# A change to a kernel

A Trainium2 kernel in raw Bass. Each change is traced through the code before it is run; then its result is given, and at the end why.

## The inputs

From the reference program:

~~~python
D_MODEL = 1024
BATCH = 1
SEQ = 256
DEPTH = 2
D_MIX = D_MODEL
SSM_WIDTH = D_MIX // 2
SSM_CH = 16
SSM_GROUPS = SSM_WIDTH // SSM_CH
SSM_STATE = 64
GM_WIDTH = D_MIX - SSM_WIDTH
GM_HEADS = 4
GM_HEAD_DIM = GM_WIDTH // GM_HEADS
GM_CHUNK = 128
D_FF = ((8 * D_MODEL // 3 + 127) // 128) * 128
IN_COLS = SSM_WIDTH + 2 * GM_WIDTH
EPS = 1e-6
DT_MIN = 1e-3
DT_MAX = 1e-1
kernel_name = "hybrid_s5_gmlp_macaron"
_drawn_inputs = setup_inputs
def setup_inputs(seed: int = 0) -> dict:
    key = jax.random.key(seed)
    ks = jax.random.split(key, 26)
    f32 = jnp.float32
    nrm = lambda k, shape, scale: scale * jax.random.normal(k, shape, f32)
    gain = lambda k, shape: 1.0 + 0.05 * jax.random.normal(k, shape, f32)
    n_idx = jnp.arange(SSM_STATE, dtype=f32)
    return {
        "x": jax.random.normal(ks[0], (BATCH, SEQ, D_MODEL), f32),
        "norm_ffn1": gain(ks[1], (DEPTH, D_MODEL)),
        "ffn1_w_in": nrm(ks[2], (DEPTH, D_MODEL, 2 * D_FF), D_MODEL ** -0.5),
        "ffn1_w_out": nrm(ks[3], (DEPTH, D_FF, D_MODEL), D_FF ** -0.5),
        "norm_mix": gain(ks[4], (DEPTH, D_MODEL)),
        "mix_w_in": nrm(ks[5], (DEPTH, D_MODEL, IN_COLS), D_MODEL ** -0.5),
        "ssm_a_re": -0.5 + nrm(ks[6], (DEPTH, SSM_GROUPS, SSM_STATE), 0.01),
        "ssm_a_im": math.pi * n_idx + nrm(ks[7], (DEPTH, SSM_GROUPS, SSM_STATE), 0.01),
        "ssm_log_dt": jax.random.uniform(ks[8], (DEPTH, SSM_GROUPS), f32,
                                         math.log(DT_MIN), math.log(DT_MAX)),
        "ssm_b_re": nrm(ks[9], (DEPTH, SSM_GROUPS, SSM_STATE, SSM_CH), (2 * SSM_CH) ** -0.5),
        "ssm_b_im": nrm(ks[10], (DEPTH, SSM_GROUPS, SSM_STATE, SSM_CH), (2 * SSM_CH) ** -0.5),
        "ssm_c_re": nrm(ks[11], (DEPTH, SSM_GROUPS, SSM_CH, SSM_STATE), (2 * SSM_STATE) ** -0.5),
        "ssm_c_im": nrm(ks[12], (DEPTH, SSM_GROUPS, SSM_CH, SSM_STATE), (2 * SSM_STATE) ** -0.5),
        "ssm_d": nrm(ks[13], (DEPTH, SSM_GROUPS, SSM_CH), 1.0),
        "ssm_glu_w": nrm(ks[14], (DEPTH, SSM_GROUPS, SSM_CH, 2 * SSM_CH), SSM_CH ** -0.5),
        "ssm_glu_b": nrm(ks[15], (DEPTH, SSM_GROUPS, 2 * SSM_CH), 0.02),
        "gm_v_gain": gain(ks[16], (DEPTH, GM_WIDTH)),
        "gm_w_s": nrm(ks[17], (DEPTH, GM_HEADS, GM_CHUNK, GM_CHUNK), 0.5 * GM_CHUNK ** -0.5),
        "gm_b_s": 1.0 + nrm(ks[18], (DEPTH, GM_HEADS, GM_CHUNK), 0.1),
        "gain_ssm_out": gain(ks[19], (DEPTH, SSM_WIDTH)),
        "gain_gm_out": gain(ks[20], (DEPTH, GM_WIDTH)),
        "mix_w_out": nrm(ks[21], (DEPTH, D_MIX, D_MODEL), D_MIX ** -0.5),
        "norm_ffn2": gain(ks[22], (DEPTH, D_MODEL)),
        "ffn2_w_in": nrm(ks[23], (DEPTH, D_MODEL, 2 * D_FF), D_MODEL ** -0.5),
        "ffn2_w_out": nrm(ks[24], (DEPTH, D_FF, D_MODEL), D_FF ** -0.5),
        "norm_final": gain(ks[25], (D_MODEL,)),
    }
def setup_inputs(seed=0):
    import zlib
    import numpy as np
    out = dict(_drawn_inputs(seed))
    spreads = {}
    factors = {'ssm_a_re': 200.0,
     'ssm_glu_b': 2.83,
     'gm_v_gain': 5.142,
     'norm_ffn2': 2.919,
     'ssm_a_im': 26.688,
     'ssm_log_dt': 26.976,
     'ssm_b_re': 35.792,
     'ssm_b_im': 36.144,
     'ssm_c_re': 36.472,
     'ssm_c_im': 36.96}
    for name, (base, spread) in spreads.items():
        noise = np.random.default_rng([zlib.crc32(name.encode()), seed]).standard_normal(out[name].shape)
        drawn = base * np.exp(spread * noise) if base else spread * noise
        out[name] = __import__('jax').numpy.asarray(drawn.astype(out[name].dtype))
    for name, factor in factors.items():
        out[name] = (out[name] * factor).astype(out[name].dtype)
    return out
~~~

## The kernel

This version passes the check below. Parts that the changes do not touch are left out, as marked.

~~~python
import math
from contextlib import ExitStack
import numpy as np
import concourse.bass as bass
from concourse import mybir
F32 = mybir.dt.float32
F32R = mybir.dt.float32r
I32 = mybir.dt.int32
ALU = mybir.AluOpType
ACT = mybir.ActivationFunctionType
AXX = mybir.AxisListType.X
DEPTH, L, D, P = 2, 256, 1024, 128
FF = 2816
KT = D // P
FT = FF // P
NB = KT // 2
G, CH, ST = 32, 16, 64
NQ = G // 2
T = 4
NC = L // T
HEADS = 4
EPS = 1e-6
RAW, RING = 3, 3
FFN_CH = FT + FT // 2
MIX0 = FFN_CH
FFN2 = MIX0 + 10
CHUNKS = FFN2 + FFN_CH
HALVES = 2 * CHUNKS
# ... lines 29 to 34 stand in the diff
    return l * HALVES + h + 1 + RING
def slot_free_count(l, h):
    first = {0: 2, 1: 3, 2: 1}
    return l * HALVES + (first[h] if h in first else h - RING + 1 + RING)
def raw_free_count(l, c):
    first = {0: 6, 1: 2, 2: 4}
    return l * HALVES + (first[c] if c in first else 2 * c + 2)
def build(nc, a, out):
    stack = ExitStack()
    with stack:
        def sb(name, shape, dt=F32):
            return stack.enter_context(nc.sbuf_tensor(name, shape, dt))
        def sem(name):
            return stack.enter_context(nc.semaphore(name))
# ... lines 49 to 51 left out
        gw = sb("gw", [P, NQ, 2, P])
        u_blk = sb("u_blk", [P, NQ, 2, 32])
        t1 = sb("t1", [P, NQ, NC])
        t2 = sb("t2", [P, NQ, NC])
        t3 = sb("t3", [P, NQ, NC])
        ug = sb("ug", [P, 2, 512])
        vg = sb("vg", [P, 2, 512])
        vn = sb("vn", [P, 2, 512])
# ... lines 60 to 64 left out
        h_re = sb("h_re", [P, NQ, NC + 1])
        h_im = sb("h_im", [P, NQ, NC + 1])
        pad = sb("pad", [P, (10240 - 8 * NQ * (NC + 1)) // 4])
        raw = sb("raw", [P, RAW, 2048])
        w_hi = sb("w_hi", [P, RING, 1024], F32R)
        w_lo = sb("w_lo", [P, RING, 1024], F32R)
        x = sb("x", [P, KT, L])
        x_hi = sb("x_hi", [P, KT, L], F32R)
        x_lo = sb("x_lo", [P, KT, L], F32R)
# ... lines 74 to 76 left out
        cosn = sb("cosn", [P, NQ, NC])
        sinn = sb("sinn", [P, NQ, NC])
        decay = sb("decay", [P, NQ, NC])
        gw_c = sb("gw_c", [32, NQ, 2, 32])
        ws_raw = sb("ws_raw", [P, HEADS, P])
        ws_p = sb("ws_p", [P, HEADS, P])
        ws_t = ws_raw
        vgain = sb("vgain", [P, 512])
        vg_row = sb("vg_row", [1, 512])
        ident = sb("ident", [P, P])
# ... lines 87 to 94 stand in the diff
        hid = up_s
        xs2 = sb("xs2", [P, 3, L])
# ... lines 97 to 118 left out
        vms = sb("vms", [P, 8])
        vrs = sb("vrs", [P, 8])
# ... lines 121 to 123 left out
        bank = [stack.enter_context(nc.psum_tensor(f"bank{i}", [P, 512], F32)) for i in range(4)]
        acc = stack.enter_context(nc.psum_tensor("acc", [P, NB, 512], F32))
# ... lines 126 to 129 left out
        x_full, gain_full = sem("x_full"), sem("gain_full")
        stored = sem("stored")
        hi_done, lo_done, half_done = sem("hi_done"), sem("lo_done"), sem("half_done")
        gu_read, gate_done, silu_done = sem("gu_read"), sem("gate_done"), sem("silu_done")
        hid_done, hhi_done, hlo_done = sem("hid_done"), sem("hhi_done"), sem("hlo_done")
        acc_done, x_done = sem("acc_done"), sem("x_done")
        xhi_done, xlo_done = sem("xhi_done"), sem("xlo_done")
        sqa_done, diag_done, row_done, rb_done = sem("sqa_done"), sem("diag_done"), sem("row_done"), sem("rb_done")
        sq_done, ssq_done, ms_done, rstd_done = sem("sq_done"), sem("ssq_done"), sem("ms_done"), sem("rstd_done")
        const_done, zero_done, gain_t, gain_done = sem("const_done"), sem("zero_done"), sem("gain_t"), sem("gain_done")
        gain_cp = sem("gain_cp")
        pool_chain = sem("pool_chain")
        pe_held, pool_held, sp_held, act_held = sem("pe_held"), sem("pool_held"), sem("sp_held"), sem("act_held")
        small_done, w1_done, prep_mm, prep_ev = sem("small_done"), sem("w1_done"), sem("prep_mm"), sem("prep_ev")
        msb_done, ktw_done, tables_done, gw_done = sem("msb_done"), sem("ktw_done"), sem("tables_done"), sem("gw_done")
        ku_done = sem("ku_done")
        zs_done, u_done, e_done, rot_done, turn_done = sem("zs_done"), sem("u_done"), sem("e_done"), sem("rot_done"), sem("turn_done")
        scan_done, un_done, state_done = sem("scan_done"), sem("un_done"), sem("state_done")
        v_done, vsq_done, vss_done, vms_done, vrs_done, vn_done = (
            sem("v_done"), sem("vsq_done"), sem("vss_done"), sem("vms_done"), sem("vrs_done"), sem("vn_done"))
        ug_done, s_done, gm_done = sem("ug_done"), sem("s_done"), sem("gm_done")
        y_done, yg_done, z_done, zb_done, tanh_done, o_done, yt_done = (
            sem("y_done"), sem("yg_done"), sem("z_done"), sem("zb_done"), sem("tanh_done"), sem("o_done"), sem("yt_done"))
        oss_done, oms_done, ors_done, on_done, yT_done = (
            sem("oss_done"), sem("oms_done"), sem("ors_done"), sem("on_done"), sem("yT_done"))
# ... lines 155 to 160 stand in the diff
        def x_fin(k):
            return (t1, t2)[k // 4][:].rearrange("p q n -> p (q n)")[:, (k % 4) * L:(k % 4) * L + L]
        def spread(ap, n):
            return ap.unsqueeze(2).broadcast_to([ap.shape[0], ap.shape[1], n])
        block = stack.enter_context(nc.Block())
        @block.sync
        def _(sp):
# ... lines 168 to 181 left out
            def load_down(l, c, it, w_out, k2):
                src = w_out[l, bass.ds(k2 * 2 * P, 2 * P), :].rearrange("(t p) m -> p t m", p=P)
                load(l, c, it, src, lambda r: r.rearrange("p (t m) -> p t m", t=2))
            def load_ffn(l, c0, w_in, w_out):
# ... lines 186 to 195 left out
                with sp.Fori(0, 3) as it:
                    for k in range(3):
                        load_down(l, c0 + FT + 2 + k, it, w_out, it * 3 + 2 + k)
# ... lines 199 to 205 stand in the diff
                small(sraw[:, 2:34], a["ssm_d"][l].rearrange("(q g) c -> q (g c)", g=2))
# ... lines 207 to 241 left out
            sp.wait_ge(stored, 2 * T * 16)
        @block.tensor
        def _(pe):
            mm = nc.tensor.matmul
            def split_ready(l, h, it=0):
                pe.wait_ge(lo_done, l * HALVES + h + 1 + 6 + it * 6)
            def three(o, hi_a, lo_a, hi_b, lo_b, first, last):
# ... lines 249 to 268 stand in the diff
                for m in range(KT):
                    w = slice(m * P, m * P + P)
# ... lines 271 to 315 left out
            def prep_group(l, it, g):
# ... lines 317 to 324 left out
                for q in range(4):
                    for r in range(2):
                        ins = mm(bank[2][:, q * 32:(q + 1) * 32],
                                 w1[:, r, q].rearrange("p s g c -> p (s g c)"),
                                 cw[:, r, bass.ds(n * 4 + q, 1), 0, :, :].rearrange("p q g c -> p (q g c)"),
                                 start=r == 0, stop=r == 1)
# ... lines 331 to 338 stand in the diff
                    prep_small(l)
                up_chunk(l, c0 + 3, 0, ffn_i, 3)
# ... lines 341 to 367 left out
            def in_half(l, k, half, banks):
# ... lines 369 to 371 left out
                for k2 in range(2):
                    kt = (k % 2) * 4 + half * 2 + k2
                    if k < 2:
                        pe.wait_ge(xlo_done, l * 32 + 8 + kt + 1)
                    w = slice(k2 * 512, k2 * 512 + 512)
                    for hh in range(2):
                        t = slice(hh * P, hh * P + P)
                        last = three(bank[banks[hh]][:, :], x_hi[:, kt, t], x_lo[:, kt, t],
                                     w_hi[:, s, w], w_lo[:, s, w], kt == 0, kt == KT - 1)
                last.then_inc(half_done, 1)
# ... lines 382 to 388 stand in the diff
                    for h in range(2):
# ... lines 390 to 392 left out
                if b < NB - 1:
# ... lines 394 to 402 stand in the diff
                in_chunk(l, 0, (0, 1))
# ... lines 404 to 415 left out
                in_half(l, 2, 1, (2, 3))
# ... lines 417 to 422 stand in the diff
                for q in range(NQ):
                    o = bank[q // 8][:, (q % 8) * NC:(q % 8 + 1) * NC]
# ... lines 425 to 428 left out
                    ins = mm(o, cw[:, 1, q, 1:T + 1].rearrange("p j g c -> p (j g c)"), h_im[:, q, 0:NC],
# ... lines 430 to 440 stand in the diff
                            for h in range(2):
# ... lines 442 to 473 stand in the diff
            norm_sum(DEPTH * 12 + 4)
            pe.wait_ge(fin_x, KT)
            for h in range(2):
                for k in range(KT):
                    src = x_fin(k)[:, h * P:h * P + P]
# ... lines 479 to 481 left out
        def _(act):
            A = nc.scalar.activation
            def split_half(l, h, it=0):
                c = h // 2
                s = c % RAW
                if h % 2 == 0:
                    act.wait_ge(raw_full[s], (l * RAW_USES[s] + c // RAW + 1 + it) * 32)
                act.wait_ge(half_done, slot_free_count(l, h) + it * 6)
                A(w_hi[:, h % RING, :], raw[:, s, (h % 2) * 1024:(h % 2) * 1024 + 1024],
                  ACT.Copy).then_inc(hi_done, 1)
            def split(l, c, it=0):
                split_half(l, 2 * c, it)
                split_half(l, 2 * c + 1, it)
# ... lines 495 to 510 left out
            def hidden(l, ffn_i, f, it=None):
                n = l * 2 * FT + ffn_i * FT + f + 1 + (0 if it is None else it * 3)
                act.wait_ge(gate_done, n)
                A(gate_s[:, :], gate_s[:, :], ACT.Silu).then_inc(silu_done, 1)
                act.wait_ge(hid_done, n)
                if it is None:
                    dst = h_hi[:, f, :]
                else:
                    dst = h_hi[:, bass.ds(it * 3 + f, 1), :].rearrange("p a c -> p (a c)")
                A(dst, hid[:, :], ACT.Copy).then_inc(hhi_done, 1)
# ... lines 521 to 523 left out
            def prep_group(l, it, g):
# ... lines 525 to 527 left out
                act.sem_inc(act_held, 1)
                for k in range(2):
# ... lines 530 to 545 stand in the diff
                    A(cd[:, 0, 0].rearrange("p q c -> p (q c)"), bank[3][:, 0:256], ACT.Copy)
                    A(cd[:, 0, 1].rearrange("p q c -> p (q c)"), bank[3][:, 256:512], ACT.Copy,
# ... lines 548 to 567 stand in the diff
                        prep_group(l, it, 0)
# ... lines 569 to 571 left out
                        prep_group(l, it, 1)
# ... lines 573 to 592 stand in the diff
                norm_in(l, 1, MIX0 + 1)
                split(l, MIX0 + 2)
                act.wait_ge(rstd_done, l * 3 + 2)
                act.wait_ge(half_done, half_count(l, 2 * MIX0 + 3))
                for h in range(2):
                    A(zs(h), bank[h][:, :], ACT.Copy, scale=rstd_c[:, h:h + 1]).then_inc(zs_done, 1)
# ... lines 599 to 607 left out
                act.wait_ge(half_done, half_count(l, 2 * MIX0 + 11))
                for h in range(2):
                    A(ug[:, h, :], bank[h][:, :], ACT.Gelu_apprx_tanh, scale=rstd_c[:, h:h + 1]).then_inc(ug_done, 1)
                def row_sums(src, n):
# ... lines 612 to 628 stand in the diff
                split(l, MIX0 + 8)
                split(l, MIX0 + 9)
# ... lines 631 to 633 left out
            for b in range(NB):
                act.wait_ge(x_done, DEPTH * 12 + b + 1)
                if b > 1:
                    act.wait_ge(sq_done, DEPTH * 12 + b - 1)
                A(xsq[b % 2][:, :], x[:, 2 * b:2 * b + 2, :].rearrange("p k c -> p (k c)"),
                  ACT.Square).then_inc(sqa_done, 1)
# ... lines 640 to 652 stand in the diff
                    ALU.mult, ALU.subtract).then_inc(xlo_done, 1)
            def residual(l, b, accs, last_half, scale):
                if b < NB - 1:
                    dve.wait_ge(acc_done, l * ACCS + accs + b + 1)
                else:
                    dve.wait_ge(half_done, half_count(l, last_half))
# ... lines 659 to 674 left out
            def hidden(l, ffn_i, c0, f, it=None):
                step = 0 if it is None else it
                n = l * 2 * FT + ffn_i * FT + f + 1 + step * 3
                dve.wait_ge(half_done, half_count(l, 2 * (c0 + f) + 1) + step * 6)
                if f == 0:
                    dve.wait_ge(rb_done, l * 2 + ffn_i + 1)
                o = bank[f % 3]
                TT(gate_s[:, :], o[:, 0:L], rstd[:, :], ALU.mult).then_inc(gate_done, 1)
                dve.wait_ge(hlo_done, n)
                TT(up_s[:, :], o[:, L:2 * L], rstd[:, :], ALU.mult).then_inc(gu_read, 1)
                dve.wait_ge(silu_done, n)
                dve.wait_ge(gu_read, n + 3)
                TT(hid[:, :], gate_s[:, :], up_s[:, :], ALU.mult).then_inc(hid_done, 1)
                dve.wait_ge(hhi_done, n)
                if it is None:
                    hi, lo = h_hi[:, f, :], h_lo[:, f, :]
                else:
                    r = bass.ds(it * 3 + f, 1)
                    hi, lo = (t[:, r, :].rearrange("p a c -> p (a c)") for t in (h_hi, h_lo))
                TT(lo, hid[:, :], hi.bitcast(F32), ALU.subtract).then_inc(hlo_done, 1)
            def ffn(l, ffn_i, c0):
# ... lines 696 to 712 stand in the diff
                for k in range(2):
                    split(l, c0 + 30 + k)
                if ffn_i == 0:
                    dve.wait_ge(msb_done, l + 1)
# ... lines 717 to 722 left out
            dve.sem_inc(lo_done, 6)
            dve.sem_inc(hlo_done, 1)
            dve.sem_inc(gu_read, 3)
            nc.vector.memset(x[:, :, :], 0.0).then_inc(zero_done, 1)
# ... lines 727 to 734 stand in the diff
                split(l, MIX0)
                residual_norm(l, 1, ACC_FFN, 2 * MIX0 - 1, 0.5)
# ... lines 737 to 745 left out
                dve.wait_ge(tables_done, l + 1)
                dve.wait_ge(ku_done, l + 1)
                TT(t1[:, :, :], e_re, cosn[:, :, :], ALU.mult).then_inc(rot_done, 1)
# ... lines 749 to 755 stand in the diff
                                             0.0, ALU.mult, ALU.add).then_inc(scan_done, 1)
                dve.wait_ge(turn_done, l * 2 + 2)
# ... lines 758 to 776 stand in the diff
                    for i in range(HEADS):
# ... lines 778 to 783 stand in the diff
                for i in range(HEADS):
                    w = slice(i * P, i * P + P)
                    STT(vg[:, :, w], bank[2 + i // 2][:, (i % 2) * L:(i % 2) * L + L].rearrange("p (h d) -> p h d", h=2),
                        sv[:, 96 + i:97 + i], ug[:, :, w], ALU.add, ALU.mult).then_inc(gm_done, 1)
# ... lines 788 to 794 left out
                def out_split(first, n):
                    for i in range(4):
                        k = first + i
                        src = turned[n][i // 2][:, (i % 2) * L:(i % 2) * L + L]
                        g = gain[:, 24 + k:25 + k]
                        dve.wait_ge(yT_done, l * 4 + 2 * n + i // 2 + 1)
                        TS(x_hi[:, k, :], src, g, None, ALU.mult).then_inc(yh_done, 1)
# ... lines 802 to 815 stand in the diff
                    q = slice(8 * hf, 8 * hf + 8)
                    STT(t3[:, q, :], t2[:, q, :], 1.0, t3[:, q, :], ALU.add, ALU.mult).then_inc(o_done, 1)
                dve.wait_ge(o_done, l * 2 + 2)
# ... lines 819 to 828 stand in the diff
                ffn(l, 1, FFN2)
            for b in range(NB):
# ... lines 831 to 837 stand in the diff
            for h in range(2):
# ... lines 839 to 843 left out
        def _(pool):
            steps = [0]
            def link(ins):
                steps[0] += 1
                ins.then_inc(pool_chain, 1)
                pool.wait_ge(pool_chain, steps[0])
# ... lines 850 to 857 left out
            def copy(o, i):
                link(nc.gpsimd.tensor_copy(o, i))
            def inv_sqrt(o, m, done):
                n = neg_half[:, 0:1]
                ins = nc.gpsimd.tensor_tensor(o, m, n.broadcast_to([P, m.shape[1]]), ALU.pow)
                ins.then_inc(done, 1)
            def squares(l, n):
                for b in range(NB):
                    pool.wait_ge(sqa_done, l * 12 + 4 * n + b + 1)
                    lo, hi = xsq[b % 2][:, 0:L], xsq[b % 2][:, L:2 * L]
                    if b == 0:
                        ins = nc.gpsimd.tensor_tensor(xs2[:, 0, :], lo, hi, ALU.add)
                    else:
                        tt(xs2[:, 1, :], lo, hi, ALU.add)
                        ins = nc.gpsimd.tensor_tensor(xs2[:, 0, :], xs2[:, 0, :], xs2[:, 1, :], ALU.add)
# ... lines 873 to 882 left out
            def S(i, n=1):
                return sc[:, i:i + n, :].rearrange("p i q -> p (i q)")
# ... lines 885 to 890 left out
            def exp(o, arg):
# ... lines 892 to 899 left out
                horner(p, r, [1 / 5040, 1 / 720, 1 / 120, 1 / 24, 1 / 6, 0.5, 1.0, 1.0])
# ... lines 901 to 914 stand in the diff
            for t in (w1, cw, kt_w):
                v = t[:].rearrange(("p a b c d e -> p (a b c d e)" if len(t.shape) == 6 else "p a b c -> p (a b c)"))
                link(nc.gpsimd.memset(v, 0.0))
            restart()
            with pool.Fori(0, DEPTH) as l:
# ... lines 920 to 998 left out
                for i in range(T + 1):
# ... lines 1000 to 1002 left out
                    for g2 in range(2):
                        rows = slice(ST * g2, ST * g2 + ST)
# ... lines 1005 to 1013 left out
                cmul4 = [four(cr), four(ci)]
# ... lines 1015 to 1027 stand in the diff
                        n *= 2
                        if n < NC:
# ... lines 1030 to 1037 stand in the diff
                        pool.sem_inc(pool_held, 1)
                    for g2 in range(2):
                        rows = slice(ST * g2, ST * g2 + ST)
                        dst = w1[rows, :, :, :, g2, :].rearrange("p r q s c -> p (r q s) c")
                        ins = nc.gpsimd.tensor_copy(dst, bp[rows, i].rearrange("p r q s c -> p (r q s) c"))
                        if g2:
                            ins.then_inc(w1_done, 1)
                            pool.wait_ge(w1_done, l * 4 + i + 1)
                            pool.sem_inc(pool_held, 1)
# ... lines 1047 to 1053 stand in the diff
                   spread(sv[96:128, 48:64], 32), ALU.mult)
# ... lines 1055 to 1083 stand in the diff
                squares(l, 2)
                pool.wait_ge(ms_done, l * 3 + 3)
# ... lines 1086 to 1088 left out
            pool.wait_ge(ms_done, DEPTH * 3 + 1)
# ... lines 1090 to 1103 left out
~~~

## The check

Each version is built for the chip and then run in the instruction-level simulator with its race detector on. The run must end, and the outputs must be finite and agree with the reference within bounds. A version can fail by a data race, a semaphore race, a deadlock, NaN or inf, wrong values, a read of memory that it has not written, or a refusal by the build. The simulator fills memory that was never written with NaN and refuses most reads of bytes that still belong to an earlier tile.

## Change 1, to the kernel above

~~~diff
--- before.py
+++ after.py
@@ -29,6 +29,9 @@
 RAW_USES = [len([c for c in range(CHUNKS) if c % RAW == s]) for s in range(RAW)]
 ACCS = 3 * (2 * FT + 8)
 ACC_FFN, ACC_MIX = 3 * FT, 3 * FT + 3 * 8
+GAIN_FIN = 3 * KT * DEPTH
+GAIN_OUT = GAIN_FIN + KT
+GAINS = GAIN_OUT + 2 * 4 * DEPTH
 PREP = 8
 LOADS = 22
 def half_count(l, h):
@@ -87,8 +90,8 @@
         ones = sb("ones", [P, P])
         neg_half = sb("neg_half", [P, 1])
         neg_one = sb("neg_one", [P, 1])
-        gain_rows = ws_p[0:DEPTH * 32 + 8, 0, :]
-        gains = sb("gains", [P, DEPTH * 32 + 8])
+        gain_rows = ws_p[0:GAINS, 0, :]
+        gains = sb("gains", [P, GAINS])
         gain = sb("gain", [P, 32])
         gate_s = sb("gate_s", [P, L])
         up_s = sb("up_s", [P, L])
@@ -155,6 +158,7 @@
         fin_x, fin_t, fin_y = sem("fin_x"), sem("fin_t"), sem("fin_y")
         yh_done = sem("yh_done")
         turned = ((acc[:, 0, :], acc[:, 1, :]), (bank[2][:, :], bank[3][:, :]))
+        z_bank = ((bank[2], bank[3]), (bank[0], bank[1]))
         fin_banks = ((bank[0][:, :], bank[1][:, :]), (acc[:, 0, :], acc[:, 1, :]))
         def zs(h):
             return (t1, t2)[h][:].rearrange("p q n -> p (q n)")[:, 0:512]
@@ -199,7 +203,7 @@
             def small(dst, src):
                 sp.dma_start(dst, src).then_inc(small_full, 16)
             def load_small(l):
-                sp.wait_ge(const_done, 1)
+                sp.wait_ge(const_done, 2)
                 small(spk[:, 0, :], a["ssm_a_re"][l].rearrange("(q g) p -> q (g p)", g=2))
                 small(spk[:, 1, :], a["ssm_a_im"][l].rearrange("(q g) p -> q (g p)", g=2))
                 small(sraw[:, 0:2], a["ssm_log_dt"][l].rearrange("(q g) -> q g", g=2))
@@ -249,20 +253,23 @@
                 mm(o, hi_a, hi_b, start=first, stop=False)
                 mm(o, hi_a, lo_b, start=False, stop=False)
                 return mm(o, lo_a, hi_b, start=False, stop=last)
+            def up_half(l, c, it, ffn_i, f, half):
+                if half == 0:
+                    pe.wait_ge(gu_read, l * 2 * FT + ffn_i * FT + max(f + 1, 3) + it * 3)
+                o = bank[f % 3]
+                h = 2 * c + half
+                s = h % RING
+                split_ready(l, h, it)
+                for k in range(KT):
+                    if c in (0, FFN2) and half == 0:
+                        pe.wait_ge(xlo_done, l * 32 + (24 if c else 0) + k + 1)
+                    w = slice(k * P, k * P + P)
+                    last = three(o[:, half * L:half * L + L], w_hi[:, s, w], w_lo[:, s, w],
+                                 x_hi[:, k, :], x_lo[:, k, :], k == 0, k == KT - 1)
+                last.then_inc(half_done, 1)
             def up_chunk(l, c, it, ffn_i, f):
-                pe.wait_ge(gu_read, l * 2 * FT + ffn_i * FT + max(f + 1, 3) + it * 3)
-                o = bank[f % 3]
                 for half in range(2):
-                    h = 2 * c + half
-                    s = h % RING
-                    split_ready(l, h, it)
-                    for k in range(KT):
-                        if c in (0, FFN2) and half == 0:
-                            pe.wait_ge(xlo_done, l * 32 + (24 if c else 0) + k + 1)
-                        w = slice(k * P, k * P + P)
-                        last = three(o[:, half * L:half * L + L], w_hi[:, s, w], w_lo[:, s, w],
-                                     x_hi[:, k, :], x_lo[:, k, :], k == 0, k == KT - 1)
-                    last.then_inc(half_done, 1)
+                    up_half(l, c, it, ffn_i, f, half)
             def down_half(l, h, it, hi_b, lo_b, first, last):
                 s = h % RING
                 split_ready(l, h, it)
@@ -331,8 +338,9 @@
                 ins.then_inc(prep_mm, 1)
             def ffn(l, ffn_i, c0):
                 up_chunk(l, c0, 0, ffn_i, 0)
+                up_half(l, c0 + 1, 0, ffn_i, 1, 0)
                 norm_sum(l * 12 + 8 * ffn_i + 4)
-                up_chunk(l, c0 + 1, 0, ffn_i, 1)
+                up_half(l, c0 + 1, 0, ffn_i, 1, 1)
                 norm_row(l, ffn_i)
                 up_chunk(l, c0 + 2, 0, ffn_i, 2)
                 if ffn_i == 0:
@@ -382,7 +390,9 @@
             def in_chunk(l, k, banks):
                 for half in range(2):
                     in_half(l, k, half, banks)
-            pe.wait_ge(const_done, 2)
+            pe.wait_ge(const_done, 1)
+            pe.wait_ge(gain_full, 16 * 6)
+            nc.tensor.transpose(bank[3][:, 0:GAINS], gain_rows[:, :], ident[0:GAINS, 0:GAINS]).then_inc(gain_t, 1)
             pe.wait_ge(x_full, 16 * 2 * T)
             for b in range(NB):
                 for k in range(2):
@@ -394,9 +404,7 @@
                     ins.then_inc(acc_done, 1)
                 else:
                     ins.then_inc(half_done, RING)
-            pe.wait_ge(gain_full, 16 * (5 * DEPTH + 1))
-            nr = DEPTH * 32 + 8
-            nc.tensor.transpose(bank[3][:, 0:nr], gain_rows[:, :], ident[0:nr, 0:nr]).then_inc(gain_t, 1)
+            pe.wait_ge(const_done, 2)
             pe.wait_ge(gain_done, 1)
             with pe.Fori(0, DEPTH) as l:
                 ffn(l, 0, 0)
@@ -417,6 +425,11 @@
                 in_chunk(l, 3, (2, 3))
                 in_chunk(l, 4, (0, 1))
                 in_chunk(l, 5, (0, 1))
+                pe.wait_ge(vn_done, l * 8 + 8)
+                for i in range(HEADS):
+                    ins = mm(bank[2 + i // 2][:, (i % 2) * L:(i % 2) * L + L], ws_t[:, i, :],
+                             vn[:, :, i * P:(i + 1) * P], start=True, stop=True)
+                ins.then_inc(s_done, 1)
                 pe.wait_ge(ug_done, l * 2 + 2)
                 pe.wait_ge(state_done, l * 2 + 2)
                 pe.wait_ge(ktw_done, l * 10 + 10)
@@ -430,11 +443,6 @@
                              start=False, stop=True)
                     if q % 8 == 7:
                         ins.then_inc(y_done, 1)
-                pe.wait_ge(vn_done, l * 8 + 8)
-                for i in range(HEADS):
-                    ins = mm(bank[2 + i // 2][:, (i % 2) * L:(i % 2) * L + L], ws_t[:, i, :],
-                             vn[:, :, i * P:(i + 1) * P], start=True, stop=True)
-                ins.then_inc(s_done, 1)
                 def turn(src, o):
                     for b in range(2):
                         for i in (2 * b, 2 * b + 1):
@@ -442,32 +450,29 @@
                                 c = (i % 2) * L + h * P
                                 ins = nc.tensor.transpose(o[b][:, c:c + P], src[:, h, i * P:(i + 1) * P], ident[:, :])
                         ins.then_inc(yT_done, 1)
-                pe.wait_ge(gw_done, l + 1)
-                for hf in range(2):
-                    if hf == 0:
-                        pe.wait_ge(yg_done, l * 2 + 2)
-                    else:
-                        pe.wait_ge(gm_done, l * 4 + 4)
-                    for f in range(2):
-                        for q in range(8):
-                            ins = mm(bank[2 * hf + f][:, q * NC:(q + 1) * NC], gw[:, 8 * hf + q, f, :],
-                                     t1[:, 8 * hf + q, :], start=True, stop=True)
-                    ins.then_inc(z_done, 1)
                 pe.wait_ge(on_done, l * 4 + 2)
                 pe.sem_inc(pe_held, 1)
                 turn(vg, turned[0])
+                pe.wait_ge(gw_done, l + 1)
+                pe.wait_ge(gm_done, l * 4 + 4)
+                for hf in range(2):
+                    pe.wait_ge(yg_done, l * 2 + hf + 1)
+                    for f in range(2):
+                        for q in range(8):
+                            ins = mm(z_bank[hf][f][:, q * NC:(q + 1) * NC], gw[:, 8 * hf + q, f, :],
+                                     t1[:, 8 * hf + q, :], start=True, stop=True)
+                    ins.then_inc(z_done, 1)
                 def out_chunk(k, first, last):
                     for half in range(2):
                         kt = (4 + 2 * k + half) % KT
+                        pe.wait_ge(xlo_done, l * 32 + 16 + 2 * k + half + 1)
                         down_half(l, 2 * (MIX0 + 6 + k) + half, 0, x_hi[:, kt, :], x_lo[:, kt, :],
                                   first and half == 0, last and half == 1)
-                pe.wait_ge(xlo_done, l * 32 + 20)
                 out_chunk(0, True, False)
                 out_chunk(1, False, False)
                 pe.wait_ge(on_done, l * 4 + 4)
                 pe.sem_inc(pe_held, 1)
                 turn(ug, turned[1])
-                pe.wait_ge(xlo_done, l * 32 + 24)
                 out_chunk(2, False, False)
                 out_chunk(3, False, True)
                 ffn(l, 1, FFN2)
@@ -530,16 +535,17 @@
                     A(eb[:, q, k, :], bank[k][:, :].rearrange("p (q m) -> p q m", q=4), ACT.Copy)
                 A(m_sb[:, q, :], bank[2][:, 0:P].rearrange("p (q m) -> p q m", q=4), ACT.Copy).then_inc(prep_ev, 1)
             def ffn(l, ffn_i, c0):
+                split(l, c0 + 2)
                 act.wait_ge(row_done, l * 2 + ffn_i + 1)
                 A(rstd[:, :], bank[3][:, 0:L], ACT.Copy).then_inc(rb_done, 1)
                 hidden(l, ffn_i, 0)
-                split(l, c0 + 2)
+                split(l, c0 + 3)
                 hidden(l, ffn_i, 1)
-                split(l, c0 + 3)
+                split(l, c0 + 4)
                 hidden(l, ffn_i, 2)
                 if ffn_i == 0:
                     evac(l, 0, sv[:, :], bank[3][:, 0:100])
-                split(l, c0 + 4)
+                split(l, c0 + 5)
                 hidden(l, ffn_i, 3)
                 if ffn_i == 0:
                     act.wait_ge(prep_mm, l * PREP + 2)
@@ -548,20 +554,21 @@
                       scale=-1.0).then_inc(prep_ev, 1)
                 with act.Fori(0, 5) as it:
                     for k in range(3):
-                        split(l, c0 + 5 + k, it)
+                        split(l, c0 + 6 + k, it)
                         hidden(l, ffn_i, 4 + k, it)
                 for f in (19, 20):
-                    split(l, c0 + f + 1)
+                    split(l, c0 + f + 2)
                     hidden(l, ffn_i, f)
-                split(l, c0 + 22)
-                hidden(l, ffn_i, 21)
+                split_half(l, 2 * c0 + 46)
                 if ffn_i == 0:
                     evac(l, 2, ws_t[:].rearrange("p i (j n) -> p i j n", j=T),
                          bank[3][:, :].rearrange("p (i n j) -> p i j n", i=HEADS, j=T))
-                split(l, c0 + 23)
+                split_half(l, 2 * c0 + 47)
+                hidden(l, ffn_i, 21)
+                split_half(l, 2 * c0 + 48)
                 if ffn_i == 0:
                     evac(l, 3, vgain[:, :], bank[3][:, :])
-                split(l, c0 + 24)
+                split_half(l, 2 * c0 + 49)
                 with act.Fori(0, 2) as it:
                     split(l, c0 + 25, it)
                     if ffn_i == 0:
@@ -573,20 +580,20 @@
                     split_half(l, 2 * c0 + 55, it)
                 split(l, c0 + 31)
                 split(l, c0 + 32)
-            for l in range(DEPTH):
-                for i, name in enumerate(("norm_ffn1", "norm_mix", "norm_ffn2")):
-                    act.dma_start(gain_rows[l * 32 + i * 8:l * 32 + i * 8 + 8, :],
-                                 a[name][l].rearrange("(t p) -> t p", p=P)).then_inc(gain_full, 16)
-                for i, name in enumerate(("gain_ssm_out", "gain_gm_out")):
-                    act.dma_start(gain_rows[l * 32 + 24 + i * 4:l * 32 + 28 + i * 4, :],
-                                 a[name][l].rearrange("(t p) -> t p", p=P)).then_inc(gain_full, 16)
-            act.dma_start(gain_rows[DEPTH * 32:DEPTH * 32 + 8, :],
-                         a["norm_final"].rearrange("(t p) -> t p", p=P)).then_inc(gain_full, 16)
+            for i, name in enumerate(("norm_ffn1", "norm_mix", "norm_ffn2", "norm_final")):
+                src = a[name] if name == "norm_final" else a[name].rearrange("l d -> (l d)")
+                n = src.shape[0] // P
+                act.dma_start(gain_rows[i * KT * DEPTH:i * KT * DEPTH + n, :],
+                              src.rearrange("(t p) -> t p", p=P)).then_inc(gain_full, 16)
+            for i, name in enumerate(("gain_ssm_out", "gain_gm_out")):
+                first = GAIN_OUT + i * 4 * DEPTH
+                act.dma_start(gain_rows[first:first + 4 * DEPTH, :],
+                              a[name].rearrange("l (t p) -> (l t) p", p=P)).then_inc(gain_full, 16)
             act.wait_ge(gain_t, 1)
-            A(gains[:, :], bank[3][:, 0:DEPTH * 32 + 8], ACT.Copy).then_inc(gain_done, 1)
+            A(gains[:, :], bank[3][:, 0:GAINS], ACT.Copy).then_inc(gain_done, 1)
             with act.Fori(0, DEPTH) as l:
                 split(l, 0)
-                act.wait_ge(gain_cp, l + 1)
+                act.wait_ge(gain_cp, l * 2 + 2)
                 norm_in(l, 0, 1)
                 ffn(l, 0, 0)
                 split(l, MIX0)
@@ -612,17 +619,18 @@
                     for h in range(2):
                         A(xsq[h][:, :], src[:, h, :], ACT.Square,
                           accum_out=oss[:, 2 * n + h:2 * n + h + 1]).then_inc(oss_done, 1)
+                split_half(l, 2 * MIX0 + 14)
+                act.wait_ge(gm_done, l * 4 + 4)
+                row_sums(vg, 0)
                 for hf in range(2):
                     act.wait_ge(y_done, l * 2 + hf + 1)
                     A(t1[:, 8 * hf:8 * hf + 8, :].rearrange("p q n -> p (q n)"), bank[hf][:, :],
                       ACT.Gelu_apprx_tanh).then_inc(yg_done, 1)
-                act.wait_ge(gm_done, l * 4 + 4)
-                row_sums(vg, 0)
                 for hf in range(2):
                     act.wait_ge(zb_done, l * 4 + 2 * hf + 1)
                     A(t2[:, 8 * hf:8 * hf + 8, :], t2[:, 8 * hf:8 * hf + 8, :], ACT.Tanh,
                       scale=0.5).then_inc(tanh_done, 1)
-                split(l, MIX0 + 7)
+                split_half(l, 2 * MIX0 + 15)
                 act.wait_ge(yt_done, l * 2 + 2)
                 act.wait_ge(oss_done, l * 4 + 2)
                 row_sums(ug, 1)
@@ -640,13 +648,14 @@
         @block.vector
         def _(dve):
             TT, TS, STT = nc.vector.tensor_tensor, nc.vector.tensor_scalar, nc.vector.scalar_tensor_tensor
+            def split_half(l, h, it=0):
+                s = h // 2 % RAW
+                dve.wait_ge(hi_done, l * HALVES + h + 1 + it * 6)
+                TT(w_lo[:, h % RING, :], raw[:, s, (h % 2) * 1024:(h % 2) * 1024 + 1024],
+                   w_hi[:, h % RING, :].bitcast(F32), ALU.subtract).then_inc(lo_done, 1)
             def split(l, c, it=0):
-                s = c % RAW
-                for half in range(2):
-                    h = 2 * c + half
-                    dve.wait_ge(hi_done, l * HALVES + h + 1 + it * 6)
-                    TT(w_lo[:, h % RING, :], raw[:, s, half * 1024:half * 1024 + 1024],
-                       w_hi[:, h % RING, :].bitcast(F32), ALU.subtract).then_inc(lo_done, 1)
+                split_half(l, 2 * c, it)
+                split_half(l, 2 * c + 1, it)
             def norm_lo(l, n, k):
                 dve.wait_ge(xhi_done, l * 24 + n * 8 + k + 1)
                 STT(x_lo[:, k, :], x[:, k, :], gain[:, n * 8 + k:n * 8 + k + 1], x_hi[:, k, :].bitcast(F32),
@@ -696,17 +705,15 @@
                 split(l, c0 + 1)
                 mean(l, 2 * ffn_i)
                 norm_diag(l, ffn_i)
-                hidden(l, ffn_i, c0, 0)
-                for f in (1, 2):
-                    split(l, c0 + 1 + f)
+                for f in range(3):
+                    split(l, c0 + 2 + f)
                     hidden(l, ffn_i, c0, f)
                 with dve.Fori(0, 6) as it:
                     for k in range(3):
-                        split(l, c0 + 4 + k, it)
+                        split(l, c0 + 5 + k, it)
                         hidden(l, ffn_i, c0, 3 + k, it)
-                split(l, c0 + 22)
+                split(l, c0 + 23)
                 hidden(l, ffn_i, c0, 21)
-                split(l, c0 + 23)
                 with dve.Fori(0, 2) as it:
                     for k in range(3):
                         split(l, c0 + 24 + k, it)
@@ -727,8 +734,12 @@
             dve.wait_ge(zero_done, 1)
             with dve.Fori(0, DEPTH) as l:
                 dve.wait_ge(gain_done, 1)
-                nc.vector.tensor_copy(gain[:, :], gains[:, bass.ds(l * 32, 32)]).then_inc(gain_cp, 1)
-                dve.wait_ge(gain_cp, l + 1)
+                for first, kinds, n, src in ((0, 3, KT, 0), (3 * KT, 2, 4, GAIN_OUT)):
+                    nc.vector.tensor_copy(
+                        gain[:, first:first + kinds * n].rearrange("p (i l t) -> p i l t", i=kinds, l=1),
+                        gains[:, src:src + kinds * n * DEPTH].rearrange("p (i l t) -> p i l t", i=kinds, l=DEPTH)[
+                            :, :, bass.ds(l, 1), :]).then_inc(gain_cp, 1)
+                dve.wait_ge(gain_cp, l * 2 + 2)
                 split(l, 0)
                 residual_norm(l, 0, 0, -1, 0.5)
                 ffn(l, 0, 0)
@@ -749,7 +760,7 @@
                 TT(t3[:, :, :], e_im, sinn[:, :, :], ALU.mult).then_inc(rot_done, 1)
                 TT(t2[:, :, :], e_im, cosn[:, :, :], ALU.mult).then_inc(rot_done, 1)
                 TT(h_re[:, :, 1:NC + 1], e_re, sinn[:, :, :], ALU.mult).then_inc(rot_done, 1)
-                split(l, MIX0 + 4)
+                split_half(l, 2 * MIX0 + 8)
                 flat = "p q n -> p (q n)"
                 dve.wait_ge(turn_done, l * 2 + 1)
                 nc.vector.tensor_tensor_scan(t3[:].rearrange(flat), decay[:].rearrange(flat), t1[:].rearrange(flat),
@@ -758,19 +769,20 @@
                 dve.wait_ge(scan_done, l * 2 + 1)
                 nc.vector.tensor_tensor_scan(t1[:].rearrange(flat), decay[:].rearrange(flat), t2[:].rearrange(flat),
                                              0.0, ALU.mult, ALU.add).then_inc(scan_done, 1)
-                split(l, MIX0 + 5)
+                split_half(l, 2 * MIX0 + 9)
+                dve.wait_ge(scan_done, l * 2 + 2)
+                TT(h_re[:, :, 1:NC + 1], t3[:, :, :], cosn[:, :, :], ALU.mult).then_inc(un_done, 1)
+                TT(t2[:, :, :], t1[:, :, :], sinn[:, :, :], ALU.mult).then_inc(un_done, 1)
+                split_half(l, 2 * MIX0 + 10)
+                TT(h_im[:, :, 1:NC + 1], t3[:, :, :], sinn[:, :, :], ALU.mult).then_inc(un_done, 1)
+                dve.wait_ge(un_done, l * 4 + 3)
+                TT(t3[:, :, :], t1[:, :, :], cosn[:, :, :], ALU.mult).then_inc(un_done, 1)
                 dve.wait_ge(vsq_done, l + 1)
                 nc.vector.tensor_reduce(vss[:, :], vn[:].rearrange("p h (i d) -> p (h i) d", d=P), AXX,
                                         ALU.add).then_inc(vss_done, 1)
                 dve.wait_ge(vss_done, l + 1)
                 TS(vms[:, :], vss[:, :], 1.0 / P, EPS, ALU.mult, ALU.add).then_inc(vms_done, 1)
-                dve.wait_ge(scan_done, l * 2 + 2)
-                TT(h_re[:, :, 1:NC + 1], t3[:, :, :], cosn[:, :, :], ALU.mult).then_inc(un_done, 1)
-                TT(t2[:, :, :], t1[:, :, :], sinn[:, :, :], ALU.mult).then_inc(un_done, 1)
-                TT(h_im[:, :, 1:NC + 1], t3[:, :, :], sinn[:, :, :], ALU.mult).then_inc(un_done, 1)
-                dve.wait_ge(un_done, l * 4 + 3)
-                TT(t3[:, :, :], t1[:, :, :], cosn[:, :, :], ALU.mult).then_inc(un_done, 1)
-                split(l, MIX0 + 6)
+                split_half(l, 2 * MIX0 + 11)
                 dve.wait_ge(vrs_done, l + 1)
                 dve.wait_ge(prep_ev, l * PREP + PREP)
                 for h in range(2):
@@ -778,6 +790,7 @@
                         w = slice(i * P, i * P + P)
                         STT(vn[:, h, w], vg[:, h, w], vrs[:, h * HEADS + i:h * HEADS + i + 1], vgain[:, w],
                             ALU.mult, ALU.mult).then_inc(vn_done, 1)
+                split(l, MIX0 + 6)
                 dve.wait_ge(s_done, l + 1)
                 dve.wait_ge(ug_done, l * 2 + 2)
                 dve.wait_ge(vn_done, l * 8 + 8)
@@ -802,14 +815,15 @@
                         dve.wait_ge(yh_done, l * 8 + 4 * n + i + 1)
                         STT(x_lo[:, k, :], src, g, x_hi[:, k, :].bitcast(F32), ALU.mult,
                             ALU.subtract).then_inc(xlo_done, 1)
+                split_half(l, 2 * MIX0 + 14)
                 out_norm(vg, 0)
+                out_split(4, 0)
                 for hf in range(2):
                     dve.wait_ge(z_done, l * 2 + hf + 1)
                     q = slice(8 * hf, 8 * hf + 8)
-                    v = [bank[2 * hf + f][:, :].rearrange("p (q n) -> p q n", n=NC) for f in range(2)]
+                    v = [z_bank[hf][f][:, :].rearrange("p (q n) -> p q n", n=NC) for f in range(2)]
                     TT(t2[:, q, :], v[1], spread(sv[:, 80 + 8 * hf:88 + 8 * hf], NC), ALU.add).then_inc(zb_done, 1)
                     STT(t3[:, q, :], v[0], 0.5, spread(b1h[:, q], NC), ALU.mult, ALU.add).then_inc(zb_done, 1)
-                out_split(4, 0)
                 for hf in range(2):
                     dve.wait_ge(tanh_done, l * 2 + hf + 1)
                     dve.wait_ge(zb_done, l * 4 + 2 * hf + 2)
@@ -819,10 +833,10 @@
                 for h in range(2):
                     nc.vector.transpose(ug[:, h, :].rearrange("p (q c) -> p q c", c=32),
                                         t3[:, :, 32 * h:32 * h + 32]).then_inc(yt_done, 1)
-                split(l, MIX0 + 7)
-                split(l, MIX0 + 8)
+                split_half(l, 2 * MIX0 + 15)
                 out_norm(ug, 1)
                 out_split(0, 1)
+                split(l, MIX0 + 8)
                 split(l, MIX0 + 9)
                 split(l, FFN2)
                 residual_norm(l, 2, ACC_MIX, 2 * FFN2 - 1, 1.0)
@@ -831,7 +845,7 @@
                 residual(DEPTH, b, 0, -1, 0.5)
             dve.wait_ge(x_done, DEPTH * 12 + NB)
             for k in range(KT):
-                TS(x_fin(k), x[:, k, :], gains[:, DEPTH * 32 + k:DEPTH * 32 + k + 1], None, ALU.mult).then_inc(fin_x, 1)
+                TS(x_fin(k), x[:, k, :], gains[:, GAIN_FIN + k:GAIN_FIN + k + 1], None, ALU.mult).then_inc(fin_x, 1)
             dve.wait_ge(ssq_done, 3 * DEPTH + 1)
             TS(ms_c[:, :], bank[3][:, 0:2], 1.0 / D, EPS, ALU.mult, ALU.add).then_inc(ms_done, 1)
             dve.wait_ge(rstd_done, 3 * DEPTH + 1)
@@ -901,14 +915,14 @@
                 ts(k, k, -127.0, 128.0, ALU.max, ALU.min)
                 ts(ki[:, 0:NQ], k, 127.0, 8388608.0, ALU.add, ALU.mult)
                 tt(o, p, ki[:, 0:NQ].bitcast(F32), ALU.mult)
-            link(nc.gpsimd.memset(gw_c[:, :, :, :], 0.0))
-            pool.sem_inc(const_done, 1)
             link(nc.gpsimd.memset(ident[:, :], 0.0))
             link(nc.gpsimd.affine_select(out=ident[:, :], in_=ident[:, :], compare_op=ALU.not_equal, fill=1.0,
                                          base=0, pattern=[[-1, P]], channel_multiplier=1))
             link(nc.gpsimd.memset(two_ident, 0.0))
             link(nc.gpsimd.affine_select(out=two_ident, in_=two_ident, compare_op=ALU.not_equal, fill=2.0,
                                          base=0, pattern=[[-1, P]], channel_multiplier=1))
+            pool.sem_inc(const_done, 1)
+            link(nc.gpsimd.memset(gw_c[:, :, :, :], 0.0))
             link(nc.gpsimd.memset(neg_half[:, :], -0.5))
             link(nc.gpsimd.memset(neg_one[:, :], -1.0))
             nc.gpsimd.memset(ones[:, :], 1.0).then_inc(const_done, 1)
@@ -1015,13 +1029,13 @@
                 cmul(bps(0, 3), bps(1, 3), cmul4[0], cmul4[1], b4[0], b4[1], u4, v4)
                 for s in (2, 1, 0):
                     cmul(bps(0, s), bps(1, s), four(lr), four(li), bps(0, s + 1), bps(1, s + 1), u4, v4)
-                def make_tables():
-                    link(nc.gpsimd.memset(cosn[:, :, 0:1], 1.0))
-                    link(nc.gpsimd.memset(sinn[:, :, 0:1], 0.0))
-                    copy(S(0), S(24))
-                    copy(S(1), S(26))
-                    n = 1
-                    while n < NC:
+                def make_tables(n, last):
+                    if n == 1:
+                        link(nc.gpsimd.memset(cosn[:, :, 0:1], 1.0))
+                        link(nc.gpsimd.memset(sinn[:, :, 0:1], 0.0))
+                        copy(S(0), S(24))
+                        copy(S(1), S(26))
+                    while n < last:
                         big = [t_[:, 0:NQ * n].rearrange("p (q n) -> p q n", n=n) for t_ in (pt1, pt2)]
                         cmul(cosn[:, :, n:2 * n], sinn[:, :, n:2 * n], spread(S(0), n), spread(S(1), n),
                              cosn[:, :, 0:n], sinn[:, :, 0:n], big[0], big[1])
@@ -1030,8 +1044,9 @@
                             cmul(S(2), S(3), S(0), S(1), S(0), S(1), S(5), S(6))
                             copy(S(0), S(2))
                             copy(S(1), S(3))
-                    copy(decay[:, :, :], spread(S(29), NC))
-                    nc.gpsimd.memset(decay[:, :, 0:1], 0.0).then_inc(tables_done, 1)
+                    if n == NC:
+                        copy(decay[:, :, :], spread(S(29), NC))
+                        nc.gpsimd.memset(decay[:, :, 0:1], 0.0).then_inc(tables_done, 1)
                 for i in range(4):
                     if i:
                         pool.wait_ge(prep_mm, l * PREP + 4 + i)
@@ -1047,7 +1062,9 @@
                         else:
                             link(ins)
                     if i == 0:
-                        make_tables()
+                        make_tables(1, 16)
+                    elif i == 1:
+                        make_tables(16, 32)
                 pool.wait_ge(prep_ev, l * PREP + PREP)
                 dg = pt1[96:128, :].rearrange("p (q c) -> p q c", c=32)
                 tt(dg, ident[96:128, 96:128].unsqueeze(1).broadcast_to([32, NQ, 32]),
@@ -1055,29 +1072,34 @@
                 nc.gpsimd.tensor_tensor(m_sb[96:128, :, :], m_sb[96:128, :, :], dg, ALU.add).then_inc(msb_done, 1)
                 pool.wait_ge(msb_done, l + 1)
                 pool.sem_inc(pool_held, 1)
+                pool.wait_ge(msb_done, l + 1)
+                pool.sem_inc(pool_held, 1)
+                make_tables(32, NC)
                 squares(l, 1)
                 pool.wait_ge(ms_done, l * 3 + 2)
                 inv_sqrt(rstd_c[:, :], ms_c[:, :], rstd_done)
-                link(nc.gpsimd.memset(gw[:].rearrange("p q f m -> p (q f m)"), 0.0))
-                for j in range(T):
-                    rows = slice(32 * j, 32 * j + 32)
-                    copy(gw[rows, :, :, rows].rearrange("p q f m -> p (q f) m"),
-                         gw_c[:].rearrange("p q f m -> p (q f) m"))
-                pool.sem_inc(gw_done, 1)
                 link(nc.gpsimd.memset(h_re[:, :, 0:1], 0.0))
                 nc.gpsimd.memset(h_im[:, :, 0:1], 0.0).then_inc(ku_done, 1)
+                link(nc.gpsimd.memset(gw[:].rearrange("p q f m -> p (q f m)"), 0.0))
                 pool.wait_ge(rot_done, l * 4 + 2)
                 nc.gpsimd.tensor_tensor(t1[:, :, :], t1[:, :, :], t3[:, :, :], ALU.add).then_inc(turn_done, 1)
                 pool.wait_ge(rot_done, l * 4 + 4)
                 nc.gpsimd.tensor_tensor(t2[:, :, :], t2[:, :, :], h_re[:, :, 1:NC + 1], ALU.subtract).then_inc(turn_done, 1)
-                pool.wait_ge(vms_done, l + 1)
-                inv_sqrt(vrs[:, :], vms[:, :], vrs_done)
                 pool.wait_ge(un_done, l * 4 + 2)
                 nc.gpsimd.tensor_tensor(h_re[:, :, 1:NC + 1], h_re[:, :, 1:NC + 1], t2[:, :, :],
                                         ALU.subtract).then_inc(state_done, 1)
                 pool.wait_ge(un_done, l * 4 + 4)
                 nc.gpsimd.tensor_tensor(h_im[:, :, 1:NC + 1], h_im[:, :, 1:NC + 1], t3[:, :, :],
                                         ALU.add).then_inc(state_done, 1)
+                pool.wait_ge(vms_done, l + 1)
+                inv_sqrt(vrs[:, :], vms[:, :], vrs_done)
+                pool.wait_ge(state_done, l * 2 + 2)
+                pool.sem_inc(pool_held, 1)
+                for j in range(T):
+                    rows = slice(32 * j, 32 * j + 32)
+                    copy(gw[rows, :, :, rows].rearrange("p q f m -> p (q f) m"),
+                         gw_c[:].rearrange("p q f m -> p (q f) m"))
+                pool.sem_inc(gw_done, 1)
                 for i in range(2):
                     pool.wait_ge(oms_done, l * 2 + i + 1)
                     inv_sqrt(ors[:, 2 * i:2 * i + 2], oms[:, 2 * i:2 * i + 2], ors_done)
~~~

### Trace

1. Hunks in the diff's order.
   - Constants: GAIN_FIN = 48, GAIN_OUT = 56, GAINS = 72. gain_rows and gains are resized by name. z_bank is new: pair 0 is banks 2, 3 and pair 1 is banks 0, 1.
   - SP: load_small waits const_done 2.
   - PE ffn: up_chunk is split into up_half, and norm_sum sits between the halves of chunk c0+1.
   - PE start: the gain transpose into bank 3 moves ahead of the x work.
   - PE mix: the ws_t matmuls (banks 2, 3) move before y. turn(vg) into acc moves before z. z uses z_bank. out_chunk waits xlo_done per half.
   - ACT: splits run one chunk earlier, with some halves moved. There are six gain DMAs. row_sums(vg) moves before the y gelu.
   - DVE: split_half, splits one chunk earlier, two gain copies, later vss, out_split(4, 0) before the z reads.
   - Pool: ident before const_done 1, make_tables in three parts, gw copies after state_done.

2. Gain layout. "norm_ffn1", "norm_mix" and "norm_ffn2" start at rows 0, 16 and 32 with 16 rows each. norm_final takes 48 to 55, and the two out gains take 56 to 63 and 64 to 71. The copy for l = 1, i = 2 reads columns 40 to 47 into gain 16 to 23, which is norm_ffn2 of layer 1. The second copy, i = 1, l = 1, reads 68 to 71 into gain 28 to 31. The last TS reads 48 + k. Six DMAs give 96, and PE waits 16 * 6. The layout agrees.

3. gain_cp rises by two a layer. DVE and ACT wait l * 2 + 2, so 2 and then 4: both copies have finished.

4. Does the early transpose read an unfinished ident? `pool.sem_inc(const_done, 1)` now follows the linked affine_select calls, each of which waits on pool_chain. ones is guarded by `pe.wait_ge(const_done, 2)` before the loop. The gw_c memset is linked before the memset that raises const_done to 2, and load_small waits for that. bank 3 is copied out before gain_done, on which PE waits before the layers. All three orders hold.

5. Early splits in ffn, c0 = 0. ACT split(2) makes halves 4 and 5. Half 5 waits slot_free_count = 5 - 3 + 1 + 3 = 6, which is three preset plus halves 0, 1 and 2. PE does half 2 before norm_sum, so this needs neither norm_sum nor norm_row. DVE makes the lo parts of 4 and 5 after norm_diag, which precedes PE's wait for them.
   Middle trip, f = 10: split(12) half 25 needs half 22, the first half of up chunk 11. That waits gu_read 12, so with three preset it needs the reads of hidden 0 to 8. Both engines do those earlier.

6. Does the early split form a cycle with the evacuations? ACT split(c0+4) needs half 6, which PE makes after prep_small, while evac 0 follows that split. A cycle would need prep_small to wait for evac 0; its body is left out. At the end, half 47 needs half 44 before ACT's hidden(21), and the hlo_done waits of the down part are left out too. Nothing printed shows a cycle. DVE's sequence (chunks 2, 3, 4, then 5 to 22, then 23, then 24 onward) matches ACT's.

7. make_tables. The calls run n from 1 to 16, 16 to 32 and 32 to 64, and S(0) and S(1) carry the power between them. The printed code between them touches pt1 only through dg, whose reader is waited for by msb_done. Work that waits for rstd_done l * 3 + 2 comes after the third call. Whether pt1 or pt2 shares bytes with anything is in left-out lines.

8. The ws_t matmuls. They write banks 2 and 3 after vn_done l * 8 + 8. vn is made from vg, evacuated from the earlier contents, and its wait for prep_ev covers ws_t. DVE reads after s_done. z later writes banks 2 and 3 behind `pe.wait_ge(gm_done, l * 4 + 4)`, so those reads are finished.

9. z pair 1 writes banks 0 and 1, which held y. ACT reads bank[0] and then bank[1], raising yg_done once each; hf = 1 waits l * 2 + 2, after both. hf = 0 waits l * 2 + 1, which covers t1 rows 0 to 7 and writes only banks 2 and 3. Closed by `pe.wait_ge(yg_done, l * 2 + hf + 1)`.

10. DVE and Pool in the scan. DVE does the four un_done operations before vsq and vms. Pool takes un_done, raises state_done, then takes vms. Half 10's lo comes before the vsq wait and half 11's after it; half 11's hi needs half 8, whose lo precedes the scans. No cycle shows. The gw copies end before gw_done.

11. turn(vg) and the out matmuls. turn writes `turned[0]`, which is acc[:, 0, :] and acc[:, 1, :]. DVE's out_split(4, 0) reads src = turned[0][i // 2] at (i % 2) * L: i = 0 and 1 read acc bank 0, and i = 2 and 3 read acc bank 1. Each i reads twice, in the TS and in the STT, and then raises xlo_done to l * 32 + 17, 18, 19 and 20.

12. What does PE wait for before overwriting acc? The removed line was `pe.wait_ge(xlo_done, l * 32 + 20)`, after all eight reads. The new line for k = 0, half = 0 is 16 + 0 + 0 + 1 = 17, so only i = 0 has finished. down_half then runs `for m in range(KT)` with first true.
    Its output line is left out, but the 8 tiles of 256 columns fill four banks. Banks 0 to 3 cannot hold the sums, because turn(ug) writes banks 2 and 3 between out_chunk(1) and out_chunk(2), and z uses 0 and 1. The sums are therefore in acc, all of it, with acc banks 0 and 1 included.

13. Does another wait hold PE back? Before out_chunk(0), PE takes on_done l * 4 + 2 (before turn), gw_done, gm_done and yg_done. None is raised after DVE's out_split reads. split_ready for half 2 * MIX0 + 12 needs lo_done from `split(l, MIX0 + 6)`, issued by DVE before gm. PE does not wait for zb_done. So PE's writes to acc banks 0 and 1 are not ordered after the DVE reads for i = 1, 2 and 3.
    The z matmuls may delay PE, but that is only timing. The Trainium skill's PSUM page says that a TensorE write and a VectorE read of one bank and quadrant at the same time collide, and that the hardware does not arbitrate. A late read would also get out-projection sums in place of turned values.

14. The second group. out_chunk(2), half 0 waits 21, but turned[1] is banks 2 and 3, which out_chunk does not write. x_hi and x_lo index kt is ready by its own count: k = 2, half = 0 uses kt = 0 at 21. That group holds.

15. Weighing. The unordered pair occurs in each layer: DVE reads of acc for xlo counts 18 to 20 against PE writes released at 17. The left-out bodies could hide a cycle, but none is shown. Wrong values would follow only from an unlucky schedule, and the detector should name the pair first. The forecast is a data race on acc in the first layer's output projection.

Verdict before the run: it fails with a data race (chance of passing: 12 in 100).

### Result

The version failed with a data race.

~~~text
PsumBankConflict: PSUM bank conflict (core 0): PE WRITE(acc) and the earlier DVE READ(acc) both use PSUM bank 4, partitions 0-31, and nothing orders them: the earlier instruction is DVE instruction #243 and engine PE is only synchronized with DVE instructions through #241.
Prior Instruction I-5137 : DVE TensorScalarPtr wait:S[yh_done]>=R[DVE_tmp_5134] out=[dt.float32r@x_lo_set+1280:[[2048, 128], [1, 256]]] in=[dt.float32@acc_set+256:[[2048, 128], [1, 256]], dt.float32@gain_set+29:[[32, 128], [1, 1]], dt.float32@x_hi_set+1280:[[2048, 128], [1, 256]]] op0=AluOpType.mult reverse0=False op1=AluOpType.subtract reverse1=False apply_transpose=False is_tensor_scalar_addr=False is_scalar_tensor_tensor=True is_tensor_tensor_scan=False negate_second_output=False  update:S[xlo_done]++1
Current Instruction I-2240 :  PE Matmult wait:S[lo_done]>=R[PE_tmp_2237] out=[dt.float32@acc_set:[[2048, 128], [1, 256]]] in=[dt.float32r@x_hi_set+1024:[[2048, 128], [1, 256]], dt.float32r@w_hi_set:[[3072, 128], [1, 128]]] start_tensor_calc=True stop_tensor_calc=False tile_size=(128, 128) tile_position=(0, 0) 
~~~

## Trying a fix

Steps 12 and 13 found this. Bank 4 is acc's first bank; PE is synchronized through DVE #241, the i = 0 STT (count 17), while #243 is the i = 1 STT reading acc+256. PE needs `l * 32 + 20` before `out_chunk(0, True, False)`; later halves may keep separate counts.

~~~diff
--- before.py
+++ after.py
@@ -469,4 +469,5 @@
                         down_half(l, 2 * (MIX0 + 6 + k) + half, 0, x_hi[:, kt, :], x_lo[:, kt, :],
                                   first and half == 0, last and half == 1)
+                pe.wait_ge(xlo_done, l * 32 + 20)
                 out_chunk(0, True, False)
                 out_chunk(1, False, False)
~~~

Count 20 follows the STT for i = 3, and DVE waits yh_done before each STT, so all eight reads of acc precede the first out-projection matmul. No cycle arises: DVE needs only turn(vg), which PE issued earlier, and half 15 is split after these reads. The second group's banks 2 and 3 stay untouched by out_chunk. What remains is a fault hidden later in the layer, such as the next load of gw_c against the later gw copies. Chance of passing: 83 in 100.

The patched version passed the check.

The run confirms that waiting for count 20 removes the reported conflict and leaves none that the check finds; the patched version was not run on a chip. It cures the fault, and gives up the overlap of the first output matmuls with the DVE reads for i = 1 to 3. In `out_chunk` the waits for k = 0 and 1 are now redundant. The check found no fault in the next load of `gw_c`, which the try named as a remaining risk; the lines of that load are left out.

## Why change 1 failed

The Trainium skill's PSUM page gives the rule: two engines that access one bank and quadrant at the same time collide, whatever the columns, and the hardware does not arbitrate. The removed `pe.wait_ge(xlo_done, l * 32 + 20)` served twice: it showed that the operands were ready, and that acc might be overwritten. A chip is exposed to the collision, and later tiles may overwrite values not yet read. Chip behaviour: not run.

The trace in hindsight. The forecast was right. Steps 11 to 13 decided it, and they hold.

Step 12 inferred the output buffer because the output line of `down_half` is left out; the message confirms it for one tile, whose output is in `acc_set`. That the other tiles lie in `acc` too still rests on the count of banks. The reported pair lies inside the range 18 to 20 that step 15 named.

Steps 6, 7 and 8 leaned on left-out lines. The patched version keeps the early splits, the three table calls and the moved `ws_t` matmuls, so the simulator found no fault in them; that settles nothing about a chip.

To carry over. When one wait is split into smaller counts so that matmuls start sooner, check whether the old count also protected reads of the PSUM banks those matmuls overwrite. Compare by bank and quadrant, since disjoint columns do not help.
